# A change to a kernel

A Trainium2 kernel in raw Bass. Each change is traced through the code before it is run; then its result is given, and at the end why.

## The inputs

From the reference program:

~~~python
D_MODEL = 1024
BATCH = 1
SEQ = 256
DEPTH = 2
GRID_W = 64
CTX_LEN = 256
HEAD_DIM = 64
N_MOD = 6
NORM_EPS = 1e-6
ROPE_BASE = 10000.0
BLOCK = 128
HY_GROUPS = 4
HY_WIDTH = HY_GROUPS * HEAD_DIM
HY_ORDER = 2
HY_BANDS = 16
HY_EMB_DIM = 1 + 2 * HY_BANDS
HY_FILTER_WIDTH = 64
HY_SHORT_CONV = 3
HY_DECAY_MIN = 3.07
HY_DECAY_MAX = 15.35
WA_Q_HEADS = 8
WA_KV_HEADS = 2
WA_GROUP = WA_Q_HEADS // WA_KV_HEADS
WINDOW = 128
DA_HEADS = 4
DA_QK_DIM = 32
DA_V_DIM = 2 * DA_QK_DIM
DA_LAMBDA_BASE = 0.8
DA_LAMBDA_AMP = 0.6
DA_LAMBDA_RATE = 0.3
HY_COLS = (HY_ORDER + 1) * HY_WIDTH
WA_Q_COLS = WA_Q_HEADS * HEAD_DIM
WA_KV_COLS = WA_KV_HEADS * HEAD_DIM
WA_COLS = WA_Q_COLS + 2 * WA_KV_COLS
DA_QK_COLS = DA_HEADS * 2 * DA_QK_DIM
DA_COLS = 2 * DA_QK_COLS + DA_HEADS * DA_V_DIM
IN_COLS = HY_COLS + WA_COLS + DA_COLS
MIX_WIDTH = HY_WIDTH + WA_Q_COLS + DA_HEADS * DA_V_DIM
PEER_HEADS = 8
N_KEYS = 128
N_EXPERTS = N_KEYS * N_KEYS
PEER_TOPK = 16
PEER_QDIM = 256
~~~

The reference program's inputs, by name, type and shape:

~~~text
x: float32 [1, 256, 1024]
c: float32 [1, 1024]
ctx: float32 [1, 256, 1024]
c_ctx: float32 [1024]
w_mod: float32 [2, 1024, 6144]
b_mod: float32 [2, 6144]
norm1_g: float32 [2, 1024]
w_in: float32 [2, 1024, 2304]
hy_conv_w: float32 [2, 3, 768]
hy_conv_b: float32 [2, 768]
hy_w1: float32 [2, 33, 64]
hy_b1: float32 [2, 64]
hy_freq: float32 [2, 64]
hy_w2: float32 [2, 64, 64]
hy_b2: float32 [2, 64]
hy_w3: float32 [2, 64, 1024]
hy_decay: float32 [2, 2, 2, 256]
hy_bias: float32 [2, 2, 256]
wa_sink: float32 [2, 8]
da_lq1: float32 [2, 32]
da_lk1: float32 [2, 32]
da_lq2: float32 [2, 32]
da_lk2: float32 [2, 32]
da_norm_g: float32 [2, 64]
w_out: float32 [2, 1024, 1024]
norm2_g: float32 [2, 1024]
peer_wq: float32 [2, 1024, 2048]
peer_keys: float32 [2, 8, 2, 128, 128]
peer_u: float32 [2, 16384, 1024]
peer_v: float32 [2, 16384, 1024]
final_g: float32 [1024]
~~~

## The kernel

This version passes the check below. Parts that the changes do not touch are left out, as marked.

~~~python
import math
from contextlib import ExitStack
import concourse.bass as bass
import numpy as np
from concourse import mybir
F32 = mybir.dt.float32
U32 = mybir.dt.uint32
ALU = mybir.AluOpType
ACT = mybir.ActivationFunctionType
AX = mybir.AxisListType.X
P = 128
D = 1024
KD = D // P
SEQ = 256
LAYERS = 2
GRID_W = 64
EPS = 1e-6
HYW = 256
HY_COLS = 3 * HYW
FW = 64
EMB = 33
IN_COLS = 2304
WA0 = HY_COLS
DA0 = 1536
WA_HEADS, WA_KV = 8, 2
WA_SCALE = 64 ** -0.5
DA_HEADS = 4
DA_SCALE = 32 ** -0.5
HEADS = 8
TOPK = 16
NKEYS = 128
NEXP = NKEYS * NKEYS
NMOD_CHUNKS = 48
LOW = -3.0e38
BANKS = 6
AHEAD = 3
SLOTS = 4
SLOT_W = 3072
U_SLOTS, V_SLOTS, G_SLOTS = 8, 4, 4
C1 = 6.28125
C2 = 2.0 * math.pi - C1
ROUND = 12582912.0
PI_IN = 3.1415925
def lam_init_of(layer):
    return 0.8 - 0.6 * math.exp(-0.3 * layer)
def q_tiles(layer):
    return 4 if layer < LAYERS - 1 else 2
def streams(layer):
    return q_tiles(layer) // 2
LOADS = []
for _l in range(LAYERS):
    LOADS += [("mod", _l, n) for n in range(16)]
    LOADS += [("in", _l, n) for n in range(6)]
    LOADS += [("out", _l, n) for n in range(4)]
    LOADS += [("q", _l, n) for n in range(8)]
LOAD_AT = {key: n for n, key in enumerate(LOADS)}
def proj_units(layer):
    return [(c, t) for c in range(6) for t in range(4 if (layer < LAYERS - 1 or c >= 3) else 2)]
def attention_maps(layer):
    out = []
    for t in range(q_tiles(layer)):
        out += [("wa", t, h, 0) for h in range(WA_HEADS)]
        out += [("da", t, h, m) for h in range(DA_HEADS) for m in range(2)]
    return out
def stat_column(kind, t, h, m):
    return t * WA_HEADS + h if kind == "wa" else 32 + (t * DA_HEADS + h) * 2 + m
def has_pv(unit):
    return unit[0] == "wa" or unit[3] == 1
GROUPS = []
def _group(key, engine):
    GROUPS.append((key, engine))
def _plan():
    flip = ("dve", "act")
    for l in range(LAYERS):
        _group(("flt1", l), "dve")
        for n in range(16):
            _group(("mod", l, n), "dve")
            if n == 1:
                _group(("flt2", l), "dve")
            if n == 3:
                for tt in range(2):
# ... lines 82 to 100 left out
        def score(n):
            _group(("s", l, n), "dve" if maps[n][0] == "wa" and maps[n][1] < 2 else "act")
        for n in range(AHEAD):
            score(n)
# ... lines 105 to 111 left out
        for t in range(q_tiles(l)):
            for n in range(4):
                _group(("wo", l, n, t), "dve")
            if t > 0:
                for half in range(2):
                    _group(("h2T", l, t - 1, half), "act")
        for half in range(2):
            _group(("h2T", l, q_tiles(l) - 1, half), "act")
        for hp in range(2 * HEADS + 1):
            if hp < 2 * HEADS:
# ... lines 122 to 125 left out
GROUP_AT = {key: n for n, (key, _) in enumerate(GROUPS)}
FREED_COUNT = []
# ... lines 128 to 131 left out
LAST_USE = {}
# ... lines 133 to 141 left out
SQ_BEFORE = [l + sum(q_tiles(k) for k in range(l)) for l in range(LAYERS + 1)]
HEADS_BEFORE = [sum(HEADS * q_tiles(k) for k in range(l)) for l in range(LAYERS + 1)]
def build(nc, A, out):
    ctx = ExitStack()
    with ctx:
        def sb(name, shape, dt=F32):
            return ctx.enter_context(nc.sbuf_tensor("t_" + name, shape, dt))
        def sem(name):
            return ctx.enter_context(nc.semaphore(name))
# ... lines 151 to 155 left out
        ring = sb("ring", [P, SLOTS * SLOT_W])
        area_b = sb("area_b", [P, 6144])
        hT = area_h[:, :].rearrange("p (k t) -> p k t", k=KD)
        yre = area_h[:, 0:1024].rearrange("p (m n) -> p m n", m=2)
        yim = area_h[:, 1024:2048].rearrange("p (m n) -> p m n", m=2)
        z_buf = area_h[:, 2048:3072].rearrange("p (t s c) -> p t s c", t=2, s=2)
        hy_tmp = area_h[:, 3072:3584]
        hy_bias = area_h[:, 3584:4096].rearrange("p (o c) -> p o c", o=2)
        proj = area_p[:, :].rearrange("p (t c) -> p t c", t=4)
        junk = area_p[:, 0:D]
        scores = area_p[:, 0:4 * 2048]
        head_sc = area_p[:, 8192:8704].rearrange("p (b a k) -> p b a k", b=2, a=2)
        f_sum = area_a[:, 0:1024].rearrange("p (t n) -> p t n", t=2)
        f_dif = area_a[:, 1024:2048].rearrange("p (t n) -> p t n", t=2)
        f_win = area_a[:, 2048:3072]
        f_dec = area_a[:, 3072:4096]
        f_hw = area_a[:, 4096:4608]
        qkT = area_a[:, :].rearrange("p (b t) -> p b t", b=9)
        res_tmp = area_a[:, 0:256]
        qT = area_a[:, 0:1024].rearrange("p (b t) -> p b t", b=2)
        o_acc = area_a[:, 0:4096].rearrange("p (t n) -> p t n", t=4)
        diag = area_a[:, 4096:4608].rearrange("p (g n) -> p g n", g=G_SLOTS)
        w3_sb = area_y[0:FW, 0, :]
        f_arg = area_y[0:FW, 1, 0:256]
        f_rnd = area_y[0:FW, 1, 256:512]
        f_z1 = area_y[0:FW, 1, 512:768]
        f_z2 = area_y[0:FW, 1, 768:1024]
        conv_w = area_y[:, 0:3, :].rearrange("p a (b c) -> p (a b c)", b=1).rearrange("p (j c) -> p j c", j=4)
        u_prev = area_b[:, 0:3072].rearrange("p (t c) -> p t c", t=4)
        u_next = area_b[:, 3072:6144].rearrange("p (t c) -> p t c", t=4)
        p_buf = area_b[:, 0:2048].rearrange("p (n k) -> p n k", n=4)
        pT_buf = area_b[:, 2048:3072].rearrange("p (n k) -> p n k", n=2)
        rope_1 = area_a[:, 0:640]
        rope_2 = area_a[:, 640:1280]
        mod_rows = area_b[0:2, :]
        bmod_rows = area_p[0:2, 1024:7168]
        g2_rows = area_p[0:2, 7168:8192]
        da_sq = area_b[:, 4352:5376].rearrange("p (t c) -> p t c", t=4)
        gate_bc = area_b[:, 0:2048].rearrange("p (s n) -> p s n", s=2)
        a2_bc = area_b[:, 2048:4096].rearrange("p (s n) -> p s n", s=2)
        b2_bc = area_b[:, 4096:6144].rearrange("p (s n) -> p s n", s=2)
        keysT = area_b[:, 2048:4096].rearrange("p (h k) -> p h k", h=16)
        dot_junk = area_b[:, 4096:5120]
        cand = area_b[:, 5120:5376]
        cand2 = area_b[:, 5376:5632]
        onehot = area_b[:, 5632:5888]
        sc_left = area_b[:, 5888:6144].rearrange("p (a k) -> p a k", a=2)
        final_g = area_b[:, 2048:3072]
        y_flat = area_y[:, :, :].rearrange("p t n -> p (t n)")
        def wslot(key):
            s = LOAD_AT[key] % SLOTS
            return ring[:, s * SLOT_W:(s + 1) * SLOT_W]
        u_rows = [ring[:, n * D:(n + 1) * D] for n in range(U_SLOTS)]
        v_rows = [ring[:, (U_SLOTS + n) * D:(U_SLOTS + n + 1) * D] for n in range(V_SLOTS)]
        ident = sb("ident", [P, P])
        dft_c = sb("dft_c", [P, 2, 256])
        dft_s = sb("dft_s", [P, 2, 256])
        dft_i = sb("dft_i", [P, 2, 256])
        dft_cn = sb("dft_cn", [P, 2, P])
        dft_s0 = sb("dft_s0", [P, 2, P])
        cols = sb("cols", [P, 6])
        feat = sb("feat", [EMB, 256])
        rope = sb("rope", [P, 2, 192])
        mask = sb("mask", [P, 2, 512])
        iota16 = sb("iota16", [P, TOPK])
        c_raw = sb("c_raw", [P, KD * 2])
        c_tmp = sb("c_tmp", [P, KD * 2])
        c_act = sb("c_act", [P, KD, 2])
        g1 = sb("g1", [P, LAYERS, KD])
        sinks = sb("sinks", [P, LAYERS, WA_HEADS])
        nsinks = sb("nsinks", [P, LAYERS, WA_HEADS])
        lam_v = sb("lam_v", [P, 4, LAYERS * 32])
        lam_p = sb("lam_p", [P, 2, LAYERS * 32])
        lam_s = sb("lam_s", [P, 2, LAYERS])
        lam_n = sb("lam_n", [P, LAYERS])
        dag = sb("dag", [P, LAYERS, 64])
        fcol = sb("fcol", [FW, LAYERS, 3])
        w1_sb = sb("w1_sb", [EMB, LAYERS, FW])
        w2_sb = sb("w2_sb", [FW, LAYERS, FW])
        spec = sb("spec", [P, 5, 512])
        modc = sb("modc", [P, 2 * KD, 2])
        a1 = sb("a1", [P, KD, 2])
        ss = sb("ss", [P, 4])
        ms = sb("ms", [P, 4])
        rstd = sb("rstd", [P, 4])
# ... lines 241 to 262 left out
        gate = sb("gate", [P, 2, TOPK])
        idx_u = [sb(f"idx_u{b}", [P, TOPK], U32) for b in range(2)]
        idx_v = [sb(f"idx_v{b}", [P, TOPK], U32) for b in range(2)]
        dots = sb("dots", [P, 2, TOPK])
        gel = sb("gel", [P, 2, TOPK])
        wgt = sb("wgt", [P, 2, TOPK])
        bank = [ctx.enter_context(nc.psum_tensor(f"bank{b}", [P, 512], F32)) for b in range(8)]
        mod_scr = nc.dram_tensor("mod_scr", (LAYERS, 2, 6 * D), F32, kind="Internal").ap()
        u_scr = nc.dram_tensor("u_scr", (LAYERS, 2, SEQ + 2, HY_COLS), F32, kind="Internal").ap()
# ... lines 272 to 323 left out
        gate_exp = sem("gate_exp")
        idx_ready = sem("idx_ready")
        idxv_ready = sem("idxv_ready")
        u_in = [sem(f"u_in{n}") for n in range(U_SLOTS)]
        v_in = [sem(f"v_in{n}") for n in range(V_SLOTS)]
        dot_done = sem("dot_done")
        gelu_done = sem("gelu_done")
        w_ready = sem("w_ready")
        diag_ready = sem("diag_ready")
        v_used = sem("v_used")
        acc_done = sem("acc_done")
        gate_r = sem("gate_r")
        gate_done = sem("gate_done")
# ... lines 337 to 340 left out
        def wait_group(eng, key):
            eng.wait_ge(pe_group, GROUP_AT[key] + 1)
        def wait_taken(eng, key):
            n = GROUP_AT[key]
            eng.wait_ge(freed_sem[GROUPS[n][1]], FREED_COUNT[n])
        def stand_alone(eng):
            eng.nop(nofuse=True)
        def at(key):
            return bank[GROUP_AT[key] % BANKS]
        const_list = [
            (ident[:, :], A["k_ident"]), (dft_c[:, :, :], A["k_dft_c"]), (dft_s[:, :, :], A["k_dft_s"]),
# ... lines 352 to 365 left out
        CONSTS = 16 * len(const_list)
        block = ctx.enter_context(nc.Block())
        @block.sync
        def _(sp):
            for dst, src in const_list:
                sp.dma_start(dst, src).then_inc(consts_in, 16)
            sp.dma_start(u_scr[:, :, 0:SEQ + 2:SEQ + 1, :], A["k_zrows"]).then_inc(zrow_out, 16)
            def load_weights(kind, l, n):
                at_n = LOAD_AT[kind, l, n]
                if at_n >= SLOTS:
                    wait_group(sp, LAST_USE[LOADS[at_n - SLOTS]])
                if kind == "mod" and l > 0 and n == 0:
                    sp.wait_ge(dot_done, TOPK * HEADS_BEFORE[l])
                    sp.wait_ge(v_used, TOPK * HEADS_BEFORE[l])
                src, width = {"mod": (A["w_mod"], 384), "in": (A["w_in"], 384),
                              "out": (A["w_out"], 256), "q": (A["peer_wq"], 256)}[kind]
                dst = wslot((kind, l, n))[:, 0:KD * width].rearrange("p (k c) -> p k c", k=KD)
                sp.dma_start(dst, src[l].rearrange("(k p) c -> p k c", p=P)[:, :, n * width:(n + 1) * width]) \
                    .then_inc(w_in_slot[at_n % SLOTS], 16)
# ... lines 385 to 445 left out
        def _(pe):
            def open_group(key):
                n = GROUP_AT[key]
                if n >= BANKS:
                    pe.wait_ge(freed_sem[GROUPS[n - BANKS][1]], FREED_COUNT[n - BANKS])
                return bank[n % BANKS]
            def close(ins):
                ins.then_inc(pe_group, 1)
            def weights(kind, l, n, width):
                k = LOAD_AT[kind, l, n]
                pe.wait_ge(w_in_slot[k % SLOTS], 16 * (k // SLOTS + 1))
                return wslot((kind, l, n))[:, 0:KD * width].rearrange("p (k c) -> p k c", k=KD)
            def transposes(key, blocks):
                ps = open_group(key)
                for n, src in enumerate(blocks):
                    last = nc.tensor.transpose(ps[:, n * P:(n + 1) * P], src, ident[:, :])
                close(last)
            pe.wait_ge(consts_in, CONSTS)
            o_count = 0
            for l in range(LAYERS):
                T, S = q_tiles(l), streams(l)
# ... lines 467 to 469 left out
                for n in range(16):
# ... lines 471 to 480 left out
                    if n == 3:
                        pe.wait_ge(sin_done, 2 * l + 2)
                        pe.wait_ge(w3_in, 32 * (l + 1))
                        for tt in range(2):
                            for o in range(2):
                                ps = open_group(("flt3", l, tt, o))
                                close(nc.tensor.matmul(ps[:, :], f_z2[:, tt * P:(tt + 1) * P],
                                                       w3_sb[:, o * 512:(o + 1) * 512], start=True, stop=True))
                    if n == 8:
                        pe.wait_ge(fsum_ready, 4 * (l + 1))
                        for k in range(5):
# ... lines 492 to 495 left out
                            for tt in range(2):
                                last = nc.tensor.matmul(ps[:, :], mat[:, tt, :], rhs[:, tt, :],
                                                        start=tt == 0, stop=tt == 1)
                            close(last)
                wait_taken(pe, ("mod", l, 15))
                ps = open_group(("col", l))
                for k in range(2 * KD):
                    last = nc.tensor.transpose(ps[:, 2 * k:2 * k + 2], mod_rows[:, k * P:(k + 1) * P],
                                               ident[0:2, 0:2])
                close(last)
# ... lines 506 to 510 left out
                for c, t in proj_units(l):
                    w = weights("in", l, c, 384)
                    ps = open_group(("pj", l, c, t))
                    for kk in range(KD):
                        last = nc.tensor.matmul(ps[:, 0:384], hT[:, kk, t * P:(t + 1) * P], w[:, kk, :],
                                                start=kk == 0, stop=kk == KD - 1)
                    close(last)
# ... lines 518 to 535 left out
                for o in range(2):
                    if o == 1:
                        pe.wait_ge(z_ready, 2 * (l + 1))
                    for m in range(2):
                        for name, mat in (("re", dft_c), ("im", dft_s)):
                            ps = open_group((name, l, o, m))
                            for tt in range(2):
                                if o == 0:
                                    z = area_p[:, :].rearrange("p (s t c) -> p s t c", s=2, t=2)[:, 0:S, tt, 512:768]
                                else:
                                    z = z_buf[:, tt, 0:S, :]
                                last = nc.tensor.matmul(ps[:, 0:S * HYW], mat[:, tt, m * P:(m + 1) * P], z,
                                                        start=tt == 0, stop=tt == 1)
                            close(last)
                    pe.wait_ge(y_spec, 4 * l + 2 * o + 2)
                    for tt in range(2):
                        ps = open_group(("inv", l, o, tt))
                        for m in range(2):
                            for mat, y in ((dft_c, yre), (dft_i, yim)):
                                last = nc.tensor.matmul(ps[:, 0:S * HYW], mat[:, m, tt * P:(tt + 1) * P],
                                                        y[:, m, 0:S * HYW], start=(m == 0 and mat is dft_c),
                                                        stop=(m == 1 and mat is dft_i))
                        close(last)
                maps = attention_maps(l)
# ... lines 560 to 562 left out
                def score(n):
# ... lines 564 to 570 left out
                    else:
                        hm = 2 * h + m
                        r, b, kb = 32 * (hm % 4), 5 + hm // 4, 7 + hm // 4
                        rows = slice(r, r + 32)
                    close(nc.tensor.matmul(ps[:, 0:width], qkT[rows, b, t * P:(t + 1) * P], qkT[rows, kb, keys],
                                           start=True, stop=True))
                def transpose_probs(n, combs):
                    kind, t, h, m = maps[n]
                    if kind == "wa":
                        pe.wait_ge(exp_done, maps_before + n + 1)
                    else:
                        pe.wait_ge(comb_done, combs_before + combs)
                    transposes(("pt", l, n), [p_buf[:, n % 4, c * P:(c + 1) * P] for c in range(4 if t < 2 else 2)])
                def times_values(n, e):
# ... lines 585 to 587 left out
                    if h == 0:
                        o_count += 1
                        if o_count > 2:
                            pe.wait_ge(o_taken, o_count - 2)
                    ob = bank[6 + (o_count - 1) % 2]
                    col = WA0 + 640 + 64 * (h // 4) if kind == "wa" else DA0 + 512 + 64 * h
                    chunks = list(range(4)) if t < 2 else [2, 3]
                    for i, c in enumerate(chunks):
                        last = nc.tensor.matmul(ob[:, h * 64:(h + 1) * 64], pT_buf[:, e % 2, i * P:(i + 1) * P],
                                                proj[:, c, col:col + 64], start=i == 0, stop=i == len(chunks) - 1)
                    if h == (WA_HEADS if kind == "wa" else DA_HEADS) - 1:
# ... lines 599 to 617 left out
                for kk in range(KD - 2, KD):
                    wait_taken(pe, ("yT", l, kk))
                tiles_before = sum(q_tiles(k) for k in range(l))
                def transpose_h2(t):
                    pe.wait_ge(h2_ready, tiles_before + t + 1)
                    for half in range(2):
                        transposes(("h2T", l, t, half),
                                   [area_y[:, t, (half * 4 + j) * P:(half * 4 + j + 1) * P] for j in range(4)])
                for t in range(T):
                    for n in range(4):
                        w = weights("out", l, n, 256)
                        ps = open_group(("wo", l, n, t))
                        for kk in range(KD):
                            last = nc.tensor.matmul(ps[:, 0:256], hT[:, kk, t * P:(t + 1) * P], w[:, kk, :],
                                                    start=kk == 0, stop=kk == KD - 1)
                        close(last)
                    if t > 0:
                        transpose_h2(t - 1)
                transpose_h2(T - 1)
                wait_taken(pe, ("h2T", l, T - 1, 1))
                pe.wait_ge(keys_in, 16 * (l + 1))
                for hp in range(2 * HEADS + 1):
                    if hp < 2 * HEADS:
                        w = weights("q", l, hp // 2, 256)
                        c = (hp % 2) * P
                        ps = open_group(("q", l, hp))
                        for kk in range(KD):
                            last = nc.tensor.matmul(ps[:, 0:T * P], w[:, kk, c:c + P], hT[:, kk, 0:T * P],
                                                    start=kk == 0, stop=kk == KD - 1)
                        close(last)
                    if hp > 0:
                        wait_taken(pe, ("q", l, hp - 1))
                        ps = open_group(("sc", l, hp - 1))
                        for t in range(T):
                            last = nc.tensor.matmul(ps[:, t * P:(t + 1) * P],
                                                    qT[:, (hp - 1) % 2, t * P:(t + 1) * P], keysT[:, hp - 1, :],
                                                    start=True, stop=True)
                        close(last)
                base = HEADS_BEFORE[l]
                NH = HEADS * T
                def v_head(g, b, first):
                    if not first:
                        pe.wait_ge(acc_done, (g + (base - 1)) * 2)
                    for j in range(TOPK):
                        pe.wait_ge(v_in[j % V_SLOTS], (g + base) * 64 + 16 * (j // V_SLOTS) + 16)
                        pe.wait_ge(diag_ready, (g + base) * TOPK + j + 1)
                        for half in range(2):
                            last = nc.tensor.matmul(bank[2 * b + half][:, :], diag[:, j % G_SLOTS, :],
                                                    v_rows[j % V_SLOTS][:, half * 512:(half + 1) * 512],
                                                    start=j == 0, stop=j == TOPK - 1)
                        last.then_inc(v_used, 1)
                wait_taken(pe, ("sc", l, 2 * HEADS - 1))
                v_head(0, 0, True)
                v_head(1, 1, True)
                with pe.Fori(1, NH // 2 - 1) as i:
                    v_head(i * 2, 0, False)
                    v_head(i * 2 + 1, 1, False)
                v_head(NH - 2, 0, False)
                v_head(NH - 1, 1, False)
                pe.wait_ge(acc_done, 2 * (base + NH))
        @block.scalar
        def _(act):
            chained = [0]
            def chain(ins):
                chained[0] += 1
                ins.then_inc(act_c, 1)
                act.wait_ge(act_c, chained[0])
            def freed(ins):
                ins.then_inc(act_freed, 1)
            act.wait_ge(consts_in, CONSTS)
            nc.scalar.activation(c_tmp[:, :], c_raw[:, :], ACT.Exp, scale=-1.0).then_inc(c_exp, 1)
            act.wait_ge(lam_sum, 1)
            nc.scalar.activation(lam_s[:, :, :], lam_s[:, :, :], ACT.Exp).then_inc(lam_exp, 1)
            for l in range(LAYERS):
                T, S = q_tiles(l), streams(l)
                for n, z in enumerate((f_z1, f_z2)):
                    act.wait_ge(sin_arg, 2 * l + n + 1)
                    nc.scalar.activation(z, f_arg, ACT.Sin).then_inc(sin_done, 1)
                act.wait_ge(win_arg, l + 1)
                for tt in range(2):
                    if tt:
                        act.wait_ge(fsum_ready, 4 * l + 2)
                    nc.scalar.activation(f_win, f_dec, ACT.Exp, scale=cols[:, tt:tt + 1]).then_inc(win_done, 1)
                for n in range(5):
                    wait_group(act, ("spec", l, n))
                    scale = cols[:, 4:5] if n in (0, 2, 4) else cols[:, 5:6]
                    freed(nc.scalar.activation(spec[:, n, :], at(("spec", l, n))[:, :], ACT.Copy, scale=scale))
                if l > 0:
                    act.wait_ge(peer_done, l)
                for t in range(4):
                    ins = nc.scalar.activation(junk, x_res[:, t, :], ACT.Square, accum_out=ss[:, t:t + 1])
                    if t < 3:
                        chain(ins)
                ins.then_inc(sq_ready, 1)
                act.wait_ge(mod_ready, l + 1)
                for kk in range(1, KD, 2):
                    wait_group(act, ("hT", l, kk))
                    for s in range(2):
                        ins = nc.scalar.activation(hT[:, kk, s * 256:(s + 1) * 256],
                                                   at(("hT", l, kk))[:, s * 256:(s + 1) * 256], ACT.Identity,
                                                   bias=modc[:, kk, s:s + 1], scale=a1[:, kk, s:s + 1])
                    freed(ins)
                for c, t in proj_units(l):
                    if t % 2 == 1:
# ... lines 722 to 730 left out
                def exps(n):
# ... lines 732 to 734 left out
                    width = 512 if t < 2 else 256
                    masked = kind == "wa" and t < 2
                    src = p_buf[:, n % 4, 0:width] if masked else at(("s", l, n))[:, 0:width]
                    if not masked:
                        wait_group(act, ("s", l, n))
                    ins = nc.scalar.activation(p_buf[:, n % 4, 0:width], src, ACT.Exp, bias=nm[:, c:c + 1],
                                               scale=WA_SCALE if kind == "wa" else DA_SCALE,
                                               accum_out=lsum[:, c:c + 1])
                    ins.then_inc(exp_done, 1)
                    if not masked:
                        act.wait_ge(exp_done, maps_before + n + 1)
                        act.sem_inc(act_freed, 1)
# ... lines 747 to 764 left out
                def take_h2T(t):
                    for half in range(2):
                        key = ("h2T", l, t, half)
                        wait_group(act, key)
                        freed(nc.scalar.activation(hT[:, half * 4:half * 4 + 4, t * P:(t + 1) * P],
                                                   at(key)[:, :].rearrange("p (k c) -> p k c", k=4), ACT.Copy))
                tiles_before = sum(q_tiles(k) for k in range(l))
# ... lines 772 to 779 left out
                for hp in range(2 * HEADS):
# ... lines 781 to 783 left out
                    freed(nc.scalar.activation(qT[:, hp % 2, 0:T * P], at(("q", l, hp))[:, 0:T * P], ACT.Copy))
                base = HEADS_BEFORE[l]
                NH = HEADS * T
                def copy_scores(g, b):
                    act.wait_ge(idx_ready, g + (base - 1))
                    nc.scalar.activation(head_sc[:, b, :, :].rearrange("p a k -> p (a k)"),
                                         scores[:, bass.ds(g * 256, 256)], ACT.Copy).then_inc(sc_in, 1)
                def gate_exps(g):
                    act.wait_ge(best_ready, g + (base + 1))
                    nc.scalar.activation(ebest[:, :], best_s[:, :], ACT.Exp, bias=nbest[:, 0:1],
                                         accum_out=esumb[:, 0:1]).then_inc(gate_exp, 1)
                def gelu(g, b):
                    act.wait_ge(dot_done, (g + base) * TOPK + TOPK)
                    nc.scalar.activation(gel[:, b, :], dots[:, b, :], ACT.Gelu).then_inc(gelu_done, 1)
                def diagonals(g, b, js, first=False):
                    act.wait_ge(w_ready, g + (base + 1))
                    for j in js:
                        if not (first and base == 0 and j < G_SLOTS):
                            act.wait_ge(v_used, (g + base) * TOPK + j - G_SLOTS + 1)
                        nc.scalar.activation(diag[:, j % G_SLOTS, :], ident[:, :], ACT.Copy,
                                             scale=wgt[:, b, j:j + 1]).then_inc(diag_ready, 1)
                def step(g, b, first=False, last=False):
                    if not last:
                        copy_scores(g + 1, 1 - b)
                    diagonals(g - 1, 1 - b, range(TOPK // 2), first)
                    if not last:
                        gate_exps(g + 1)
                    diagonals(g - 1, 1 - b, range(TOPK // 2, TOPK))
                    gelu(g, b)
# ... lines 813 to 827 left out
                gelu(0, 0)
                step(1, 1, first=True)
                with act.Fori(1, NH // 2 - 1) as i:
                    step(i * 2, 0)
                    step(i * 2 + 1, 1)
                step(NH - 2, 0)
                step(NH - 1, 1, last=True)
                diagonals(NH - 1, 1, range(TOPK))
            act.wait_ge(peer_done, LAYERS)
            for t in range(2):
                ins = nc.scalar.activation(junk, x_res[:, t, :], ACT.Square, accum_out=ss[:, t:t + 1])
                if t == 0:
                    chain(ins)
            ins.then_inc(sq_ready, 1)
        @block.gpsimd
        def _(pool):
            nc.gpsimd.memset(mhalf[:, :], -0.5).then_inc(pool_c, 1)
            pool.wait_ge(pool_c, 1)
            norms = [0]
            def power(dst, src, count):
                norms[0] += 1
                pool.wait_ge(ms_ready, norms[0])
                nc.gpsimd.tensor_tensor(dst, src, mhalf[:, 0:count], ALU.pow).then_inc(rstd_ready, 1)
            for l in range(LAYERS):
                T = q_tiles(l)
# ... lines 853 to 864 left out
                NH = HEADS * T
                wait_group(pool, ("sc", l, 2 * HEADS - 1))
                def gather_u(g, b, j, first=False):
                    if not (first and j < U_SLOTS):
                        pool.wait_ge(dot_done, (g + base) * TOPK + j - U_SLOTS + 1)
                    stand_alone(pool)
                    pool.indirect_dma_start(u_rows[j % U_SLOTS], None, A["peer_u"],
                                            bass.IndirectOffsetOnAxis(idx_u[b][:, j:j + 1], 0)) \
                        .then_inc(u_in[j % U_SLOTS], 16)
                def gather_v(g, b, j, first=False):
                    if not (first and j < V_SLOTS):
                        pool.wait_ge(v_used, (g + base) * TOPK + j - V_SLOTS + 1)
                    stand_alone(pool)
                    pool.indirect_dma_start(v_rows[j % V_SLOTS], None, A["peer_v"],
                                            bass.IndirectOffsetOnAxis(idx_v[b][:, j:j + 1], 0)) \
                        .then_inc(v_in[j % V_SLOTS], 16)
                def step(g, b, first=False):
                    pool.wait_ge(idx_ready, g + (base + 1))
                    pool.wait_ge(idxv_ready, g + base)
                    for j in range(TOPK):
                        gather_u(g, b, j)
                        gather_v(g - 1, 1 - b, j, first)
                pool.wait_ge(idx_ready, base + 1)
                for j in range(TOPK):
                    gather_u(0, 0, j, True)
                step(1, 1, True)
                with pool.Fori(1, NH // 2) as i:
                    step(i * 2, 0)
                    step(i * 2 + 1, 1)
                pool.wait_ge(idxv_ready, base + NH)
                for j in range(TOPK):
                    gather_v(NH - 1, 1, j)
            power(rstd[:, 0:2], ms[:, 0:2], 2)
        @block.vector
        def _(dve):
            V = nc.vector
            counts = {}
            def done(ins, signal=dve_c):
                counts[signal.name] = counts.get(signal.name, 0) + 1
                ins.then_inc(signal, 1)
                dve.wait_ge(signal, counts[signal.name])
            def freed(ins):
                done(ins, dve_freed)
            dve.wait_ge(consts_in, CONSTS)
# ... lines 909 to 926 left out
            def mean_square(tiles):
                nonlocal sq_count
                sq_count += 1
                dve.wait_ge(sq_ready, sq_count)
                done(V.tensor_scalar(ms[:, tiles], ss[:, tiles], 1.0 / D, EPS, ALU.mult, ALU.add), ms_ready)
            def await_power():
                nonlocal rstd_count
                rstd_count += 1
                dve.wait_ge(rstd_ready, rstd_count)
            for l in range(LAYERS):
                T, S = q_tiles(l), streams(l)
                dve.wait_ge(w3_in, 32 * (l + 1))
                done(V.scalar_tensor_tensor(f_dec, f_dec, -1.0, f_dec, ALU.mult, ALU.max), win_arg)
                def sine_argument(n):
                    key = ("flt1", l) if n == 0 else ("flt2", l)
                    wait_group(dve, key)
                    if n:
                        dve.wait_ge(sin_done, 2 * l + 1)
                    freed(V.tensor_scalar(f_arg, at(key)[0:FW, 0:256], fcol[:, l, 1 + n:2 + n], fcol[:, l, 0:1],
                                          ALU.add, ALU.mult))
                    done(V.tensor_scalar(f_rnd, f_arg, 1.0 / (2.0 * math.pi), ROUND, ALU.mult, ALU.add))
                    done(V.tensor_scalar(f_rnd, f_rnd, -ROUND, None, ALU.add))
                    done(V.scalar_tensor_tensor(f_arg, f_rnd, -C1, f_arg, ALU.mult, ALU.add))
                    done(V.scalar_tensor_tensor(f_arg, f_rnd, -C2, f_arg, ALU.mult, ALU.add))
                    done(V.tensor_scalar(f_arg, f_arg, PI_IN, -PI_IN, ALU.min, ALU.max), sin_arg)
# ... lines 952 to 1002 left out
                    def tap(j):
                        return conv_w[:, j:j + 1, :].to_broadcast([P, T, HY_COLS])
# ... lines 1005 to 1040 left out
                W = S * HYW
                def sv(ap):
                    return ap[:, 0:W].rearrange("p (s c) -> p s c", c=HYW)
                for o in range(2):
# ... lines 1045 to 1055 left out
                    for tt in range(2):
# ... lines 1057 to 1062 left out
                        freed(V.tensor_tensor(hy_tmp[:, 0:W], hy_tmp[:, 0:W], at(key)[:, 0:W], ALU.add))
                        dst = z_buf[:, tt, 0:S, :] if o == 0 else \
                            area_y[:, :, :].rearrange("p (s t) c -> p s t c", s=2)[:, 0:S, tt, 0:HYW]
                        done(V.tensor_tensor(dst, sv(hy_tmp), pj[:, 0:S, tt, o * HYW:(o + 1) * HYW], ALU.mult),
                             z_ready if o == 0 else dve_c)
                maps = attention_maps(l)
                maps_before = sum(len(attention_maps(k)) for k in range(l))
                def stats(n):
# ... lines 1071 to 1074 left out
                    width = 512 if t < 2 else 256
                    if kind == "wa" and t < 2:
                        freed(V.tensor_tensor_reduce(out=p_buf[:, n % 4, :], in0=at(key)[:, :], in1=mask[:, t, :],
                                                     scale=1.0, scalar=LOW, op0=ALU.add, op1=ALU.max,
# ... lines 1079 to 1086 left out
                def combine(n):
                    kind, t, h, m = maps[n]
                    c = stat_column(*maps[n])
                    width = 512 if t < 2 else 256
                    dve.wait_ge(exp_done, maps_before + n + 1)
                    done(V.reciprocal(rr[:, :], lsum[:, c - 1:c + 1]))
                    done(V.tensor_tensor(rr[:, 1:2], rr[:, 1:2], lam_n[:, l:l + 1], ALU.mult))
                    p0, p1 = p_buf[:, (n - 1) % 4, 0:width], p_buf[:, n % 4, 0:width]
                    done(V.tensor_scalar(p1, p1, rr[:, 1:2], None, ALU.mult))
                    done(V.scalar_tensor_tensor(p1, p0, rr[:, 0:1], p1, ALU.mult, ALU.add), comb_done)
                def take_outputs(n):
                    nonlocal o_count
                    kind, t, h, m = maps[n]
                    o_count += 1
                    dve.wait_ge(pv_done, o_count)
                    width, c = (512, 256) if kind == "wa" else (256, 768)
                    done(V.tensor_copy(area_y[:, t, c:c + width], bank[6 + (o_count - 1) % 2][:, 0:width]), o_taken)
                for n in range(AHEAD):
                    stats(n)
                finished = None
                e = 0
                for n, unit in enumerate(maps):
                    if unit[0] == "da" and has_pv(unit):
                        combine(n)
                    if n + AHEAD < len(maps):
                        stats(n + AHEAD)
                    if has_pv(unit):
# ... lines 1114 to 1117 left out
                        e += 1
                        if finished is not None:
                            take_outputs(finished)
                            finished = None
# ... lines 1122 to 1150 left out
                def modulated_norm(t):
                    await_power()
                    done(V.scalar_tensor_tensor(area_y[:, t, :], x_res[:, t, :], rstd[:, t:t + 1],
                                                a2_bc[:, t // 2, :], ALU.mult, ALU.mult))
                    done(V.tensor_tensor(area_y[:, t, :], area_y[:, t, :], b2_bc[:, t // 2, :], ALU.add), h2_ready)
# ... lines 1156 to 1170 left out
                done(V.memset(o_acc[:, 0:T, :], 0.0))
                base = HEADS_BEFORE[l]
                NH = HEADS * T
                CH = 27
                chain0 = counts.get(dve_c.name, 0)
                def top_k(g, b):
                    k = [0]
                    def link(ins):
                        k[0] += 1
                        ins.then_inc(dve_c, 1)
                        dve.wait_ge(dve_c, g * CH + (chain0 + k[0]))
                        if k[0] in (1, 2, 3, 4, 5, 6, 7, 8, 9, 12, 13, 14, 15, 16):
                            stand_alone(dve)
                    dve.wait_ge(sc_in, g + (base + 1))
                    stand_alone(dve)
                    for a in range(2):
                        src = head_sc[:, b, a, :]
                        link(V.max(top_s[:, a, 0:8], src))
                        link(V.max_index(top_i[:, a, 0:8], top_s[:, a, 0:8], src))
                        link(V.match_replace(sc_left[:, a, :], top_s[:, a, 0:8], src, LOW))
                        link(V.max(top_s[:, a, 8:16], sc_left[:, a, :]))
                        link(V.max_index(top_i[:, a, 8:16], top_s[:, a, 8:16], sc_left[:, a, :]))
                    link(V.tensor_copy(top_f[:, :, :], top_i[:, :, :]))
                    c3 = cand.rearrange("p (a b) -> p a b", a=TOPK)
                    link(V.tensor_tensor(c3, top_s[:, 0, :].unsqueeze(2).to_broadcast([P, TOPK, TOPK]),
                                         top_s[:, 1, :].unsqueeze(1).to_broadcast([P, TOPK, TOPK]), ALU.add))
                    link(V.max(best_s[:, 0:8], cand))
                    link(V.match_replace(cand2, best_s[:, 0:8], cand, LOW))
                    link(V.max(best_s[:, 8:16], cand2))
                    ins = V.tensor_scalar(nbest[:, :], best_s[:, 0:1], -1.0, None, ALU.mult)
                    ins.then_inc(best_ready, 1)
                    link(V.max_index(best_j[:, 0:8], best_s[:, 0:8], cand))
                    link(V.max_index(best_j[:, 8:16], best_s[:, 8:16], cand2))
                    link(V.tensor_scalar(part_u[:, 0, :], best_j[:, :], 4, None, ALU.logical_shift_right))
                    link(V.tensor_scalar(part_u[:, 1, :], best_j[:, :], 15, None, ALU.bitwise_and))
                    link(V.tensor_copy(part_f[:, :, :], part_u[:, :, :]))
                    oh = onehot.rearrange("p (s r) -> p s r", s=TOPK)
                    for a in range(2):
                        link(V.tensor_tensor(oh, part_f[:, a, :].unsqueeze(2).to_broadcast([P, TOPK, TOPK]),
                                             iota16[:, :].unsqueeze(1).to_broadcast([P, TOPK, TOPK]), ALU.is_equal))
                        link(V.tensor_tensor(oh, oh, top_f[:, a, :].unsqueeze(1).to_broadcast([P, TOPK, TOPK]),
                                             ALU.mult))
                        link(V.tensor_reduce(pick[:, a, :], oh, AX, ALU.add))
                    link(V.tensor_scalar(pick[:, 0, :], pick[:, 0, :], float(NKEYS), float(l * NEXP),
                                         ALU.mult, ALU.add))
                    assert k[0] == CH
                    V.tensor_tensor(idx_u[b][:, :], pick[:, 0, :], pick[:, 1, :], ALU.add).then_inc(idx_ready, 1)
                    dve.wait_ge(gate_exp, g + (base + 1))
                    V.reciprocal(rbest[:, :], esumb[:, :]).then_inc(gate_r, 1)
                    dve.wait_ge(gate_r, g + (base + 1))
                    V.tensor_scalar(gate[:, b, :], ebest[:, :], rbest[:, 0:1], None, ALU.mult).then_inc(gate_done, 1)
                def weights_of(g, b):
                    dve.wait_ge(gelu_done, g + (base + 1))
                    dve.wait_ge(gate_done, g + (base + 1))
                    V.tensor_tensor(wgt[:, b, :], gel[:, b, :], gate[:, b, :], ALU.mult).then_inc(w_ready, 1)
                def accumulate(g, b):
                    dve.wait_ge(v_used, (g + base) * TOPK + TOPK)
                    tile = g // HEADS
                    for half in range(2):
                        dst = area_a[:, bass.ds(tile * D + half * 512, 512)]
                        ins = V.tensor_tensor(dst, dst, bank[2 * b + half][:, :], ALU.add)
                        ins.then_inc(acc_done, 1)
                    dve.wait_ge(acc_done, (g + (base + 1)) * 2)
                def dot(g, b, j):
                    dve.wait_ge(u_in[j % U_SLOTS], (g + base) * 32 + 16 * (j // U_SLOTS) + 16)
                    tile = g // HEADS
                    V.scalar_tensor_tensor(out=dot_junk, in0=u_rows[j % U_SLOTS], scalar=1.0,
                                           in1=y_flat[:, bass.ds(tile * D, D)], op0=ALU.mult, op1=ALU.mult,
                                           accum_out=dots[:, b, j:j + 1]).then_inc(dot_done, 1)
                    dve.wait_ge(dot_done, (g + base) * TOPK + j + 1)
                def step(g, b, first=False, second=False, last=False):
                    if not first:
                        weights_of(g - 1, 1 - b)
                        if not second:
                            accumulate(g - 2, b)
                    dve.wait_ge(idx_ready, g + (base + 1))
                    V.tensor_copy(idx_v[b][:, :], idx_u[b][:, :]).then_inc(idxv_ready, 1)
                    for j in range(TOPK // 2):
                        dot(g, b, j)
                    if not last:
                        top_k(g + 1, 1 - b)
                    for j in range(TOPK // 2, TOPK):
                        dot(g, b, j)
                top_k(0, 0)
                step(0, 0, first=True)
                step(1, 1, second=True)
                with dve.Fori(1, NH // 2 - 1) as i:
                    step(i * 2, 0)
                    step(i * 2 + 1, 1)
                step(NH - 2, 0)
                step(NH - 1, 1, last=True)
                weights_of(NH - 1, 1)
                accumulate(NH - 2, 0)
                accumulate(NH - 1, 1)
                counts[dve_c.name] = chain0 + NH * CH
                dve.wait_ge(gate5_in, 16 * sum(streams(k) for k in range(l + 1)))
                for t in range(T):
                    done(V.tensor_tensor(o_acc[:, t, :], o_acc[:, t, :], gate_bc[:, t // 2, :], ALU.mult))
                    done(V.tensor_tensor(x_res[:, t, :], x_res[:, t, :], o_acc[:, t, :], ALU.add),
                         peer_done if t == T - 1 else dve_c)
            mean_square(slice(0, 2))
            await_power()
            dve.wait_ge(fg_in, 16)
            for t in range(2):
                done(V.scalar_tensor_tensor(area_y[:, t, :], x_res[:, t, :], rstd[:, t:t + 1], final_g,
                                            ALU.mult, ALU.mult), out_ready)
def _tables():
    n = 2 * SEQ
    t = np.arange(SEQ)
    ang = 2.0 * np.pi * ((t[:, None] * t[None, :]) % n) / n
    cos, sin = np.cos(ang), -np.sin(ang)
    sin[:, 0] = 0.0
    alt = np.where(t % 2 == 0, 1.0, -1.0)
    cos_alt, sin_alt = cos.copy(), sin.copy()
    cos_alt[:, 0] = alt
    sin_alt[:, 0] = alt
    def tiles(a):
        return a.reshape(2, P, -1).transpose(1, 0, 2)
    f = np.float32
    tl = np.linspace(0.0, 1.0, SEQ, dtype=f)
    bands = np.linspace(1e-4, 15, 16, dtype=f)
    phase = (f(2.0 * math.pi / SEQ) * np.arange(SEQ, dtype=f)[:, None] * bands).astype(f)
# ... lines 1293 to 1316 left out
def _lay_out(i):
    L = LAYERS
    def by_part(a):
        a = a.reshape(a.shape[:-1] + (-1, P))
        return np.moveaxis(a, -1, 0)
# ... lines 1322 to 1339 left out
def kernel(**inputs):
    import concourse.bacc as bacc
    from concourse.bass_utils import run_bass_kernel_spmd
    nc = bacc.Bacc("TRN2", target_bir_lowering=False, num_devices=1)
    arrays = {n: np.asarray(a) for n, a in inputs.items()}
    arrays = {n: np.ascontiguousarray(a) for n, a in _lay_out(arrays).items()}
    arrays.update({n: np.ascontiguousarray(a, dtype=np.float32) for n, a in _tables().items()})
    aps = {n: nc.dram_tensor(n, a.shape, F32, kind="ExternalInput").ap() for n, a in arrays.items()}
    out = nc.dram_tensor("out", (1, SEQ, D), F32, kind="ExternalOutput").ap()
    build(nc, aps, out)
    r = run_bass_kernel_spmd(nc, [arrays], core_ids=[0])
    return r.results[0]["out"]
~~~

## The check

Each version is built for the chip and then run in the instruction-level simulator with its race detector on. The run must end, and the outputs must be finite and agree with the reference within bounds. A version can fail by a data race, a semaphore race, a deadlock, NaN or inf, wrong values, a read of memory that it has not written, or a refusal by the build. The simulator fills memory that was never written with NaN and refuses most reads of bytes that still belong to an earlier tile.

## Change 1, to the kernel above

~~~diff
--- before.py
+++ after.py
@@ -36,7 +36,7 @@
 AHEAD = 3
 SLOTS = 4
 SLOT_W = 3072
-U_SLOTS, V_SLOTS, G_SLOTS = 8, 4, 4
+U_SLOTS, V_SLOTS, G_SLOTS = 4, 4, 4
 C1 = 6.28125
 C2 = 2.0 * math.pi - C1
 ROUND = 12582912.0
@@ -195,7 +195,7 @@
         a2_bc = area_b[:, 2048:4096].rearrange("p (s n) -> p s n", s=2)
         b2_bc = area_b[:, 4096:6144].rearrange("p (s n) -> p s n", s=2)
         keysT = area_b[:, 2048:4096].rearrange("p (h k) -> p h k", h=16)
-        dot_junk = area_b[:, 4096:5120]
+        dot_junk = area_b[:, 4096:4608].bitcast(mybir.dt.bfloat16)
         cand = area_b[:, 5120:5376]
         cand2 = area_b[:, 5376:5632]
         onehot = area_b[:, 5632:5888]
@@ -657,18 +657,18 @@
                 NH = HEADS * T
                 def v_head(g, b, first):
                     if not first:
-                        pe.wait_ge(acc_done, (g + (base - 1)) * 2)
+                        pe.wait_ge(acc_done, (g + base) * 2)
                     for j in range(TOPK):
-                        pe.wait_ge(v_in[j % V_SLOTS], (g + base) * 64 + 16 * (j // V_SLOTS) + 16)
+                        pe.wait_ge(v_in[j % V_SLOTS], (g + base) * (16 * TOPK // V_SLOTS) + 16 * (j // V_SLOTS) + 16)
                         pe.wait_ge(diag_ready, (g + base) * TOPK + j + 1)
                         for half in range(2):
-                            last = nc.tensor.matmul(bank[2 * b + half][:, :], diag[:, j % G_SLOTS, :],
+                            last = nc.tensor.matmul(bank[half][:, :], diag[:, j % G_SLOTS, :],
                                                     v_rows[j % V_SLOTS][:, half * 512:(half + 1) * 512],
                                                     start=j == 0, stop=j == TOPK - 1)
                         last.then_inc(v_used, 1)
                 wait_taken(pe, ("sc", l, 2 * HEADS - 1))
                 v_head(0, 0, True)
-                v_head(1, 1, True)
+                v_head(1, 1, False)
                 with pe.Fori(1, NH // 2 - 1) as i:
                     v_head(i * 2, 0, False)
                     v_head(i * 2 + 1, 1, False)
@@ -1228,11 +1228,11 @@
                     tile = g // HEADS
                     for half in range(2):
                         dst = area_a[:, bass.ds(tile * D + half * 512, 512)]
-                        ins = V.tensor_tensor(dst, dst, bank[2 * b + half][:, :], ALU.add)
+                        ins = V.tensor_tensor(dst, dst, bank[half][:, :], ALU.add)
                         ins.then_inc(acc_done, 1)
                     dve.wait_ge(acc_done, (g + (base + 1)) * 2)
                 def dot(g, b, j):
-                    dve.wait_ge(u_in[j % U_SLOTS], (g + base) * 32 + 16 * (j // U_SLOTS) + 16)
+                    dve.wait_ge(u_in[j % U_SLOTS], (g + base) * (16 * TOPK // U_SLOTS) + 16 * (j // U_SLOTS) + 16)
                     tile = g // HEADS
                     V.scalar_tensor_tensor(out=dot_junk, in0=u_rows[j % U_SLOTS], scalar=1.0,
                                            in1=y_flat[:, bass.ds(tile * D, D)], op0=ALU.mult, op1=ALU.mult,
@@ -1241,12 +1241,12 @@
                 def step(g, b, first=False, second=False, last=False):
                     if not first:
                         weights_of(g - 1, 1 - b)
-                        if not second:
-                            accumulate(g - 2, b)
                     dve.wait_ge(idx_ready, g + (base + 1))
                     V.tensor_copy(idx_v[b][:, :], idx_u[b][:, :]).then_inc(idxv_ready, 1)
                     for j in range(TOPK // 2):
                         dot(g, b, j)
+                        if j == 1 and not first and not second:
+                            accumulate(g - 2, b)
                     if not last:
                         top_k(g + 1, 1 - b)
                     for j in range(TOPK // 2, TOPK):
~~~

### Trace

1. Hunks in order.
 - `U_SLOTS` goes 8 to 4. This moves `u_rows`, `v_rows`, the `u_in` list, the first waits in `gather_u`, and the weight ring area they share.
 - `dot_junk` becomes `area_b[:, 4096:4608]` viewed as bf16, 1024 elements.
 - `v_head` waits for `acc_done` at `(g + base) * 2`, its `v_in` wait is written as a formula, it writes `bank[half]`, and head 1 is no longer `first`.
 - `accumulate` reads `bank[half]`, and the `u_in` wait of `dot` is a formula.
 - In the Vector `step`, `accumulate(g - 2, b)` moves from before the `idx_v` copy to after `dot(g, b, 1)`.

2. Ring space. `ring` has 4*3072 = 12288 columns. `u_rows` now take 0 to 4095 and `v_rows` 4096 to 8191, without overlap. The next layer's first weight load waits for `dot_done` and `v_used` at `TOPK * HEADS_BEFORE[l]`, so all rows of the earlier layer are consumed. The first gathers follow `wait_group(pool, ("sc", l, 2 * HEADS - 1))`, by which time PE has read the q weights. Ring reuse is ordered.

3. `u_in` counts. Each slot gets 16/4 = 4 gathers per head, 64 counts. `dot` waits for `(g+base)*64 + 16*(j//4) + 16`: head 0 gives 16, 32, 48, 64; head 1, j=0 gives 80; head 31, j=15 gives 31*64+64 = 2048. `gather_u(g, b, j)` waits for `dot_done` at `(g+base)*16 + j - 3`, so dot j-4 has finished and only one gather per slot semaphore is in flight. No mixed counting. For v the formula is 256/4 = 64, the old constant.

4. `dot_junk`. 512 fp32 words hold 1024 bf16 elements, matching the operand length. It lies inside the old span, clear of `cand` at 5120 and `keysT` below 4096. The real result goes to `dots`, which is fp32. The engine computes in fp32, and the output is SBUF, so the narrow PSUM write rule does not apply. Whether the builder objects to such an output beside an accumulator output is not shown; nothing printed says it does.

5. Banks. Do heads g-1 and g collide in banks 0 and 1? `v_head(g)` waits for `acc_done >= (g+base)*2`, which is both halves of every head through g-1. Head 1 at layer 0 waits for 2, head 2 for 4. `accumulate(g)` waits for `v_used` at `(g+base)*16+16`, so its reads follow all sixteen matmul pairs. PE writes and Vector reads alternate, closed by `pe.wait_ge(acc_done, (g + base) * 2)`. Head 0 of layer 1 follows layer 0's final `acc_done` wait.

6. Does the tighter wait deadlock? `v_head(1)` needs `accumulate(0)`, which runs in Vector `step(2)` after dots 0 and 1. Those need `gather_u(2,0)` and `gather_u(2,1)`; between them Pool issues `gather_v(1, 1, 0)`, waiting for `v_used >= 16-3 = 13`, all from head 0. Head 0 needs no accumulation and its diagonals come in ACT `step(1)`. Then `v_head(1)` runs, and ACT's `diagonals(1, ..., 0..7)` need `v_used` up to 16+4 = 20, reachable from gathers 0 to 3. `gate_exps(3)` follows, which unblocks Vector's `top_k(3)`. At j=4, `gather_v(1)` needs `v_used` 17, also after `accumulate(0)`; dots 0 and 1 do not depend on it.
 A middle trip is the same shifted. In the tail, `weights_of(NH-1)` waits only for gelu, then `accumulate(NH-2)` lets `v_head(NH-1)` run. No cycle is found.

7. The move of `accumulate`. Its wait `dve.wait_ge(v_used, (g + base) * TOPK + TOPK)` used to stand before `V.tensor_copy(idx_v[b][:, :], idx_u[b][:, :])`. What did it protect? `idx_v[b]` has two buffers, so the copy in `step(g)` overwrites the indices of head g-2. `gather_v(g-2, b, j)` reads `idx_v[b][:, j:j + 1]` as its offsets. The old wait required all 16 matmul pairs of head g-2, hence all its gathers landed and all index reads finished. That wait now comes after the copy.

8. Does any other wait order them? Take g=2, b=0, layer 0. Before the copy Vector waits for:
 - `gelu_done` at 2 in `weights_of(1, 1)`. ACT's `gelu(1, 1)` ends `step(1, 1)`, after `diagonals(0, 0, 8..15)`. Its last wait is `v_used >= 0*16 + 15 - 4 + 1 = 12`. That covers gathers 0 to 11 of head 0 only.
 - `gate_done` at 2 and `idx_ready` at 3, both raised by Vector itself.
 - `dot_done` at 32, from its own dots. Dot(1, 15) waited for `gather_u(1, 1, 15)`.
 Pool's order in `step(1)` at j=15 is `gather_u(1, 1, 15)`, then `gather_v(0, 0, 15, first)`. The u gather was issued before the v gather, so its completion says nothing of the v gather, not even that it was issued. That v gather only waits for `v_used >= 12`.
 `acc_done` has no wait in Vector yet, since `accumulate(0)` has not run.

9. Gathers 12 to 14 of head 0 were issued before `gather_u(1, 1, 15)`. Even if offsets are read wholly at issue, gather 15 stays uncovered. So the write of `idx_v[0][:, 15]` for head 2 and the offset read by `gather_v(0, 0, 15)` have no path between them. The same holds on each loop trip: at g=16, the copy waits on ACT's `v_used >= 14*16+12`, not `14*16+16`.

10. Other state once behind the moved wait. `wgt[1-b]` was already written before `accumulate`, and its old reader is ordered through ACT's gelu. `idx_u[1-b]` in `top_k(g+1)` was read by gathers whose dots are done. `o_acc` updates keep the trailing `acc_done` wait. `accumulate` adds no `dve_c` counts, so `CH = 27` still holds. The copy is the only unordered access.

11. Weighing. Ring, counts, banks and progress hold. The `idx_v` overwrite against the last v gather of the head two back lost its only full ordering, from `step(2, 0)` of layer 0 on. In time the gather would often have read its indices already, so values may well come out right, but a detector that works from ordering should flag it. Less likely are a builder objection to the bf16 scratch, or a pass if the detector does not track index reads of gathers. The forecast is a data race on `idx_v`.

Verdict before the run: it fails with a data race (chance of passing: 14 in 100).

### Result

The version failed with a data race.

~~~text
RaceCondition: Single-core race (core 0)
WRITE(t_idx_v0) without proper synchronization with prior op READ(t_idx_v0) that updates v_in3 to 64, but this WRITE only waited on v_in3 >= 48.
Prior Instruction I-5853 :  PL DMACopy out=[dt.float32@t_ring_set+7168:[[12288, 128], [1, 1024]]] in=[dt.float32@peer_v_set:[[1024, 32768], [1, 1024]], dt.uint32@t_idx_v0_set+15:[[16, 128], [1, 1]], R[Pool_last_index_5851]] queue=qPoolDynamic mode=Copy oob_is_err=True cce_op=AluOpType.bypass single_packet=False ant_dge_precooked=False  update:S[v_in3]+=16
Current Instruction I-8654 : DVE TensorCopy wait:S[idx_ready]>=R[DVE_tmp_8651] out=[dt.uint32@t_idx_v0_set:[[16, 128], [1, 16]]] in=[dt.uint32@t_idx_u0_set:[[16, 128], [1, 16]]]  update:S[idxv_ready]++1
~~~

## Why change 1 failed

Another version passed the same check. Against the failing version:

~~~diff
--- before.py
+++ after.py
@@ -1241,12 +1241,13 @@
                 def step(g, b, first=False, second=False, last=False):
                     if not first:
                         weights_of(g - 1, 1 - b)
-                    dve.wait_ge(idx_ready, g + (base + 1))
-                    V.tensor_copy(idx_v[b][:, :], idx_u[b][:, :]).then_inc(idxv_ready, 1)
                     for j in range(TOPK // 2):
                         dot(g, b, j)
                         if j == 1 and not first and not second:
                             accumulate(g - 2, b)
+                        if j == 1:
+                            dve.wait_ge(idx_ready, g + (base + 1))
+                            V.tensor_copy(idx_v[b][:, :], idx_u[b][:, :]).then_inc(idxv_ready, 1)
                     if not last:
                         top_k(g + 1, 1 - b)
                     for j in range(TOPK // 2, TOPK):
~~~

The message names the pair: gather I-5853 reads `t_idx_v0` at column 15 and raises `v_in3` to 64, while the Vector copy I-8654 overwrites `t_idx_v0` knowing only `v_in3` >= 48.

`v_in3` rises with j = 3, 7, 11, 15 of head 0, so 64 is `gather_v(0, 0, 15)`. Before the copy in `step(2, 0)`, Vector learns of v gathers through `weights_of(1, 1)`. That waits for `gelu(1, 1)`, which ACT issues after `diagonals(0, 0, ...)`, whose last wait is `v_used` >= 15 - 4 + 1 = 12. Matmul pair 11 had waited for `v_in3` >= 48, the number in the message. In the passing kernel, `accumulate(g - 2, b)` stood before the copy and its `dve.wait_ge(v_used, (g + base) * TOPK + TOPK)` demanded 16 pairs, hence 64. Change 1 moved it behind the copy.

The repair puts the copy after `accumulate(g - 2, b)` at `j == 1`, which restores that wait and cures the race. Steps 0 and 1 of a layer have no pending reader.

The deciding rule comes from the code's waits and the message. On a chip nothing holds the last gather's offset read ahead of the copy, so a late one would fetch rows of head 2's index. Whether timing ever lets this happen is not run.

The trace in hindsight. The forecast was right. Step 8 decided it: `v_used` >= 12 reaches only gathers 0 to 11, so `gather_v(0, 0, 15)` is free, as the message's 48 against 64 confirms.

One side remark is false. Step 6: "`weights_of(NH-1)` waits only for gelu"; it also waits for `gate_done` at `g + (base + 1)`, which Vector itself raises, so the finding of no cycle stands. The other counts recompute.

The passing version keeps the bf16 `dot_junk`, the single bank pair and the tighter `acc_done` wait, which settles for build and simulator the doubts of steps 4 to 6. No second fault was named. Step 4 left the builder's view open; no step leans on left-out lines for the verdict.

To carry over. When a block with a wait is moved past a write to a double-buffered index tile, recount what the remaining waits prove about the last gather still reading that buffer, including gathers issued after the one whose completion is known.
